# A change to a kernel

A Trainium2 kernel in Tile. Each change is traced through the code before it is run; then its result is given, and at the end why.

## The inputs

From the reference program:

~~~python
D_MODEL = 1024
BATCH = 1
SEQ = 2048
DEPTH = 1
GRID_W = 64
ROPE_THETA = 10000.0
Q_BLOCK = 128
EPS = 1e-6
MLA_HEADS = 8
Q_LORA = 384
KV_LORA = 256
MLA_NOPE = 64
MLA_ROPE = 32
MLA_V = 64
MLA_QK = MLA_NOPE + MLA_ROPE
GQA_HEADS = 8
GQA_KV_HEADS = 2
GQA_HD = 64
IN_SPLITS = (Q_LORA, KV_LORA, MLA_ROPE, GQA_HEADS * GQA_HD, GQA_KV_HEADS * GQA_HD, GQA_KV_HEADS * GQA_HD)
IN_WIDTH = sum(IN_SPLITS)
MLA_OUT = MLA_HEADS * MLA_V
GQA_OUT = GQA_HEADS * GQA_HD
MIX_WIDTH = MLA_OUT + GQA_OUT
D_FF = int(math.ceil((8 * D_MODEL / 3) / 256) * 256)
kernel_name = "hybrid_mla_gqa_axial_encoder_block"
_drawn_inputs = setup_inputs
def setup_inputs(seed: int = 0) -> dict:
    key = jax.random.key(seed)
    ks = jax.random.split(key, 20)
    L = DEPTH
    def w(k, shape, fan_in):
        return jax.random.normal(k, shape, jnp.float32) * (fan_in ** -0.5)
    def gain(k, n):
        return 1.0 + 0.02 * jax.random.normal(k, (L, n), jnp.float32)
    return {
        "x": jax.random.normal(ks[0], (BATCH, SEQ, D_MODEL), jnp.float32),
        "norm1_g": gain(ks[1], D_MODEL),
        "w_in": w(ks[2], (L, D_MODEL, IN_WIDTH), D_MODEL),
        "q_a_norm_g": gain(ks[3], Q_LORA),
        "w_q_b": w(ks[4], (L, Q_LORA, MLA_HEADS * MLA_QK), Q_LORA),
        "kv_a_norm_g": gain(ks[5], KV_LORA),
        "w_kv_b": w(ks[6], (L, KV_LORA, MLA_HEADS * (MLA_NOPE + MLA_V)), KV_LORA),
        "mla_q_norm_g": gain(ks[7], MLA_QK),
        "mla_k_norm_g": gain(ks[8], MLA_QK),
        "gqa_q_norm_g": gain(ks[9], GQA_HD),
        "gqa_k_norm_g": gain(ks[10], GQA_HD),
        "mla_out_norm_g": gain(ks[11], MLA_OUT),
        "gqa_out_norm_g": gain(ks[12], GQA_OUT),
        "w_o": w(ks[13], (L, MIX_WIDTH, D_MODEL), MIX_WIDTH),
        "norm2_g": gain(ks[14], D_MODEL),
        "w_gate": w(ks[15], (L, D_MODEL, D_FF), D_MODEL),
        "w_up": w(ks[16], (L, D_MODEL, D_FF), D_MODEL),
        "w_down": w(ks[17], (L, D_FF, D_MODEL), D_FF),
    }
def setup_inputs(seed=0):
    import zlib
    import numpy as np
    out = dict(_drawn_inputs(seed))
    spreads = {}
    factors = {'q_a_norm_g': 5.767,
     'kv_a_norm_g': 2.945,
     'mla_q_norm_g': 5.577,
     'mla_k_norm_g': 4.836,
     'gqa_q_norm_g': 4.744,
     'gqa_k_norm_g': 4.756,
     'mla_out_norm_g': 5.149,
     'gqa_out_norm_g': 5.424,
     'norm2_g': 5.124}
    for name, (base, spread) in spreads.items():
        noise = np.random.default_rng([zlib.crc32(name.encode()), seed]).standard_normal(out[name].shape)
        drawn = base * np.exp(spread * noise) if base else spread * noise
        out[name] = __import__('jax').numpy.asarray(drawn.astype(out[name].dtype))
    for name, factor in factors.items():
        out[name] = (out[name] * factor).astype(out[name].dtype)
    return out
~~~

## The kernel

This version passes the check below. Parts that the changes do not touch are left out, as marked.

~~~python
import math
from contextlib import ExitStack
import numpy as np
import concourse.bass as bass
import concourse.tile as tile
from concourse import mybir
from concourse.masks import make_identity
from concourse._compat import with_exitstack
F32 = mybir.dt.float32
F32R = mybir.dt.float32r
BF16 = mybir.dt.bfloat16
AF = mybir.ActivationFunctionType
# ... lines 13 to 16 left out
P = 128
S = 2048
NT = S // P
D = 1024
KD = D // P
QL, KVL, ROPE, NOPE, QK, VD = 384, 256, 32, 64, 96, 64
H = 8
HD = 64
GKV = 2
# ... lines 26 to 30 left out
TAB = 2 * HD + 2 * ROPE
VW = 130
CH = 512
NCH = S // CH
def _bc(ap, axis, shape):
    return ap.unsqueeze(axis).to_broadcast(shape)
@with_exitstack
def hybrid_block_kernel(
    ctx: ExitStack,
    tc: tile.TileContext,
    x, norm1_g, w_in, q_a_norm_g, w_q_b, kv_a_norm_g, w_kv_b,
# ... lines 42 to 44 left out
):
# ... lines 46 to 48 left out
    w_in, w_q_b, w_kv_b, w_o = w_in[0], w_q_b[0], w_kv_b[0], w_o[0]
    w_gate, w_up, w_down = w_gate[0], w_up[0], w_down[0]
    dram = ctx.enter_context(tc.tile_pool(name="dram", bufs=1, space=DRAM))
    const = ctx.enter_context(tc.tile_pool(name="const", bufs=1))
    d_qh = dram.tile([H, QK, S], F32, name="d_qh")
    d_ql = dram.tile([H, QK, S], F32, name="d_ql")
    d_kh = dram.tile([H, QK, S], F32, name="d_kh")
    d_kl = dram.tile([H, QK, S], F32, name="d_kl")
    d_gqh = dram.tile([H, HD, S], F32, name="d_gqh")
    d_gql = dram.tile([H, HD, S], F32, name="d_gql")
    d_gkh = dram.tile([GKV, HD, S], F32, name="d_gkh")
    d_gkl = dram.tile([GKV, HD, S], F32, name="d_gkl")
    d_v = dram.tile([H + GKV, P, NT, VW], F32, name="d_v")
    d_one = dram.tile([1, S], F32, name="d_one")
    d_x1 = dram.tile([NT, P, D], F32, name="d_x1")
    d_h = dram.tile([NCH, P, KD, CH], F32, name="d_h")
    d_s = dram.tile([2, 7, P, KD // 2, CH], F32, name="d_s")
# ... lines 66 to 74 left out
    def pst(tag=None):
        uid[0] += 1
        if "a" in pools:
            return pools["a"].tile([P, CH], F32, tag="pa", name=f"pa_{uid[0]}")
        if tag is None:
            tag = TURN[turn[0] % len(TURN)]
            turn[0] += 1
        return pools["b"].tile([P, CH], F32, tag=tag, name=f"{tag}_{uid[0]}", bufs=BANKS[tag])
    def store(dst, src):
        nc.sync.dma_start(dst, src.bitcast(F32))
    def fetch(dst, src):
        nc.sync.dma_start(dst.bitcast(F32), src)
    NG = 23
    C_QA, C_KVA, C_MO, C_GO, C_N2, C_Q, C_K, C_IN = 0, 3, 5, 9, 13, 21, 22, 23
    grow1 = const.tile([KD, P], F32, name="grow1")
    grow = const.tile([NG, P], F32, name="grow")
    gcol = const.tile([P, NG + KD], F32, name="gcol")
    grq = const.tile([P, ROPE], F32, name="grq")
    grk = const.tile([P, ROPE], F32, name="grk")
    ggq = const.tile([P, HD], F32, name="ggq")
    ggk = const.tile([P, HD], F32, name="ggk")
# ... lines 96 to 98 left out
    nc.vector.memset(grow, 1.0)
    def load_gains():
        for g, c, n in ((q_a_norm_g, C_QA, 3), (kv_a_norm_g, C_KVA, 2), (mla_out_norm_g, C_MO, 4),
                        (gqa_out_norm_g, C_GO, 4), (norm2_g, C_N2, 8)):
            nc.sync.dma_start(grow[c:c + n, :], g.rearrange("o (k p) -> (o k) p", p=P))
        nc.sync.dma_start(grow[C_Q:C_Q + 1, 0:NOPE], mla_q_norm_g[:, 0:NOPE])
        nc.sync.dma_start(grow[C_K:C_K + 1, 0:NOPE], mla_k_norm_g[:, 0:NOPE])
        nc.sync.dma_start(grq, mla_q_norm_g[0, NOPE:QK].partition_broadcast(P))
        nc.sync.dma_start(grk, mla_k_norm_g[0, NOPE:QK].partition_broadcast(P))
    small = ctx.enter_context(tc.tile_pool(name="small", bufs=4))
    def rstd(dst, src, n):
# ... lines 110 to 113 left out
        nc.vector.tensor_scalar(out=v, in0=src, scalar1=1.0 / n, scalar2=EPS,
                                op0=ALU.mult, op1=ALU.add)
        nc.scalar.activation(out=t, in_=v, func=AF.Sqrt)
        nc.vector.reciprocal(dst, t)
        nc.vector.tensor_tensor(out=v, in0=v, in1=dst, op=ALU.mult)
        nc.vector.scalar_tensor_tensor(out=t, in0=v, scalar=-0.5, in1=dst, op0=ALU.mult, op1=ALU.mult)
        nc.vector.scalar_tensor_tensor(out=dst, in0=t, scalar=1.5, in1=dst, op0=ALU.add, op1=ALU.mult)
    def split_w(hi, lo, raw, col):
        nc.scalar.activation(out=hi, in_=raw, func=AF.Copy, scale=gcol[:, col:col + 1])
        nc.vector.scalar_tensor_tensor(out=lo, in0=raw, scalar=gcol[:, col:col + 1], in1=hi,
                                       op0=ALU.mult, op1=ALU.subtract)
    def mm3(dst, ah, al, bh, bl, first, last):
        nc.tensor.matmul(dst, ah, bh, start=first, stop=False)
        nc.tensor.matmul(dst, ah, bl, start=False, stop=False)
        nc.tensor.matmul(dst, al, bh, start=False, stop=last)
    def transpose_split(hi, lo, src, n):
        for b0 in range(0, n, 4):
            m = min(4, n - b0)
            tp = pst()
            for j in range(m):
                nc.tensor.transpose(tp[:, j * P:(j + 1) * P], src[:, (b0 + j) * P:(b0 + j + 1) * P], ident)
            hv = hi[:, b0:b0 + m, :].rearrange("p a b -> p (a b)")
            lv = lo[:, b0:b0 + m, :].rearrange("p a b -> p (a b)")
            nc.scalar.copy(hv, tp[:, 0:m * P])
            nc.vector.tensor_tensor(out=lv, in0=tp[:, 0:m * P], in1=hv, op=ALU.subtract)
    a_in, a_rest, a_ps = ExitStack(), ExitStack(), ExitStack()
    awi = a_in.enter_context(tc.tile_pool(name="awi", bufs=1))
    aw = a_rest.enter_context(tc.tile_pool(name="aw", bufs=1, side="right"))
    a1 = a_rest.enter_context(tc.tile_pool(name="a1", bufs=1, side="right"))
    a2 = a_rest.enter_context(tc.tile_pool(name="a2", bufs=2, side="right"))
    pools["a"] = a_ps.enter_context(tc.tile_pool(name="pa", bufs=8, space=PSUM))
    def gain_cols(src, c, n):
        gps = pst()
        nc.tensor.transpose(gps[:, 0:n], src, ident[:n, :n])
        nc.vector.tensor_copy(gcol[:, c:c + n], gps[:, 0:n])
    WIN = 1440
    wih = [awi.tile([P, WIN], F32R, name=f"wih{k}") for k in range(KD)]
    wil = [awi.tile([P, WIN], F32R, name=f"wil{k}") for k in range(KD)]
    wqh = [aw.tile([P, H * QK], F32R, name=f"wqh{k}") for k in range(3)]
    wql = [aw.tile([P, H * QK], F32R, name=f"wql{k}") for k in range(3)]
    wkh = [aw.tile([P, H * P], F32R, name=f"wkh{k}") for k in range(2)]
    wkl = [aw.tile([P, H * P], F32R, name=f"wkl{k}") for k in range(2)]
    slots = (("stg", a2), ("qst0", a1), ("stg", a2), ("qst1", a1), ("kst0", a1), ("kst1", a1))
    slot = [0]
    def load_w(w, k, cuts, hi, lo, col):
        for c0, c1 in cuts:
            tag, pool = slots[slot[0] % len(slots)]
            slot[0] += 1
            raw = pool.tile([P, c1 - c0], F32, tag=tag, name=f"raw_{col}_{k}_{c0}")
            nc.sync.dma_start(raw, w[k * P:(k + 1) * P, c0:c1])
            split_w(hi[:, c0:c1], lo[:, c0:c1], raw, col)
    st = {}
    def a_load(t):
        d = st[t] = {}
        d["x"] = xt = a2.tile([P, D], F32, tag="x", name=f"x_{t}")
        nc.sync.dma_start(xt, x[t * P:(t + 1) * P, :])
    def a_tab(t):
# ... lines 171 to 203 stand in the diff
                                     accum_out=ss[:, 3:4])
    def a_scal1(t):
        d = st[t]
        d["r"] = r = a2.tile([P, 8], F32, tag="r", name=f"r_{t}", bufs=3)
        rstd(r[:, 0:1], d["ss"][:, 0:1], D)
        nc.vector.tensor_tensor(out=r[:, 1:2], in0=r[:, 0:1], in1=r[:, 0:1], op=ALU.mult)
        tab = d["tab"]
        for nm, g in (("tq", ggq), ("tk", ggk)):
            d[nm] = tg = a2.tile([P, 2 * HD], F32, tag=nm, name=f"{nm}_{t}")
            nc.gpsimd.tensor_tensor(out=tg[:, 0:HD], in0=tab[:, 0:HD], in1=g, op=ALU.mult)
            tv = tg[:, HD:].rearrange("p (a f n) -> p a f n", a=2, f=2)
            sv = tab[:, HD:2 * HD].rearrange("p (a f n) -> p a f n", a=2, f=2)
            gv = g.rearrange("p (a f n) -> p a f n", a=2, f=2)
            for f in range(2):
                nc.gpsimd.tensor_tensor(out=tv[:, :, f, :], in0=sv[:, :, f, :], in1=gv[:, :, 1 - f, :], op=ALU.mult)
    def a_scal2(t):
        d = st[t]
        ss, r = d["ss"], d["r"]
        nc.vector.tensor_scalar(out=r[:, 2:5], in0=ss[:, 1:4], scalar1=r[:, 1:2], scalar2=None,
                                op0=ALU.mult)
        rstd(r[:, 5:6], r[:, 2:3], QL)
        rstd(r[:, 6:7], r[:, 3:4], KVL)
        nc.vector.tensor_scalar(out=r[:, 5:7], in0=r[:, 5:7], scalar1=r[:, 0:1], scalar2=None,
                                op0=ALU.mult)
        d["r2"] = r2 = a2.tile([P, 2], F32, tag="r2", name=f"r2_{t}", bufs=3)
        nc.vector.tensor_tensor(out=r2, in0=r[:, 5:7], in1=r[:, 5:7], op=ALU.mult)
    def rope(dst, src, cc, sn, nh, dim, nm, eng=None):
        eng = eng or nc.gpsimd
        t1 = a1.tile([P, H, HD], F32, tag="t1", name=f"t1_{nm}")
        t2 = a1.tile([P, H, HD], F32, tag="t2", name=f"t2_{nm}")
        n = dim // 4
        shp = [P, nh, dim]
        eng.tensor_tensor(out=t1[:, 0:nh, 0:dim], in0=src, in1=_bc(cc, 1, shp), op=ALU.mult)
        sv = src.rearrange("p h (a f n) -> p h a f n", a=2, f=2)
        tv = t2[:, 0:nh, 0:dim].rearrange("p h (a f n) -> p h a f n", a=2, f=2)
        nv = sn.rearrange("p (a f n) -> p a f n", a=2, f=2)
        for f in range(2):
            nc.gpsimd.tensor_tensor(out=tv[:, :, :, f, :], in0=sv[:, :, :, 1 - f, :],
                                    in1=_bc(nv[:, :, f, :], 1, [P, nh, 2, n]), op=ALU.mult)
        eng.tensor_tensor(out=dst, in0=t1[:, 0:nh, 0:dim], in1=t2[:, 0:nh, 0:dim], op=ALU.add)
    def head_sums(dst, src, nh, dim, nm):
        junk = a1.tile([P, D], F32, tag="junk", name=f"jh_{nm}")
        jv = junk[:, 0:nh * dim].rearrange("p (h d) -> p h d", d=dim)
        nc.scalar.activation(out=jv, in_=src, func=AF.Square)
        nc.vector.tensor_reduce(out=dst, in_=jv, axis=AX.X, op=ALU.add)
# ... lines 249 to 256 stand in the diff
        head_sums(hs[:, 0:H], qv, H, HD, f"gq{t}")
        head_sums(hs[:, H:H + GKV], kv, GKV, HD, f"gk{t}")
        nc.vector.tensor_scalar(out=hs, in0=hs, scalar1=r[:, 1:2], scalar2=None, op0=ALU.mult)
        rstd(hs, hs, HD)
        nc.vector.tensor_scalar(out=hs, in0=hs, scalar1=r[:, 0:1], scalar2=None, op0=ALU.mult)
        nc.vector.tensor_tensor(out=gqo, in0=qv, in1=_bc(hs[:, 0:H], 2, [P, H, HD]), op=ALU.mult)
# ... lines 263 to 290 stand in the diff
        for j in range(2):
            hsl = slice(j * nh, (j + 1) * nh)
            pt = pst()
            for k in range(3):
                mm3(pt[:, 0:nh * QK], d["ch"][:, k, :], d["cl"][:, k, :],
                    wqh[k][:, j * nh * QK:(j + 1) * nh * QK], wql[k][:, j * nh * QK:(j + 1) * nh * QK],
                    k == 0, k == 2)
            qv = pt[:, 0:nh * QK].rearrange("p (h d) -> p h d", d=QK)
            head_sums(hs[:, 0, hsl], qv, nh, QK, f"q{t}_{j}")
            nc.vector.tensor_scalar(out=hs[:, 0, hsl], in0=hs[:, 0, hsl], scalar1=r2[:, 0:1],
                                    scalar2=None, op0=ALU.mult)
            rstd(hs[:, 0, hsl], hs[:, 0, hsl], QK)
            nc.vector.tensor_scalar(out=hs[:, 0, hsl], in0=hs[:, 0, hsl], scalar1=r[:, 5:6],
# ... lines 304 to 309 stand in the diff
            for k in range(2):
                mm3(pt, d["ch"][:, 3 + k, :], d["cl"][:, 3 + k, :],
                    wkh[k][:, j * CH:(j + 1) * CH], wkl[k][:, j * CH:(j + 1) * CH], k == 0, k == 1)
            kv = pt.rearrange("p (h d) -> p h d", d=P)
            kn, vv = kv[:, :, 0:NOPE], kv[:, :, NOPE:P]
            head_sums(hs[:, 1, hsl], kn, nh, NOPE, f"k{t}_{j}")
            nc.vector.tensor_scalar(out=hs[:, 1, hsl], in0=hs[:, 1, hsl], scalar1=r2[:, 1:2],
                                    scalar2=r[:, 4:5], op0=ALU.mult, op1=ALU.add)
            rstd(hs[:, 1, hsl], hs[:, 1, hsl], QK)
            nc.vector.tensor_scalar(out=rn[:, 0, hsl], in0=hs[:, 1, hsl], scalar1=r[:, 6:7],
                                    scalar2=None, op0=ALU.mult)
            nc.vector.tensor_scalar(out=rn[:, 1, hsl], in0=hs[:, 1, hsl], scalar1=r[:, 0:1],
                                    scalar2=None, op0=ALU.mult)
            nc.vector.tensor_tensor(out=ko[:, hsl, 0:NOPE], in0=kn,
                                    in1=_bc(rn[:, 0, hsl], 2, [P, nh, NOPE]), op=ALU.mult)
            nc.scalar.activation(out=vst[:, hsl, VD:P], in_=vv, func=AF.Copy, scale=r[:, 6:7])
            nc.vector.scalar_tensor_tensor(out=vst[:, hsl, 0:VD], in0=vv, scalar=r[:, 6:7],
# ... lines 327 to 335 stand in the diff
            store(d_v[0:H, :, t, :].rearrange("h p c -> p h c"), vst[:, 0:H])
    def a_t4m(t, which="qk"):
        d = st.pop(t) if which[-1] == "k" else st[t]
        tok = slice(t * P, (t + 1) * P)
        for nm, src, col, dh, dl in (("q", d["qo"], C_Q, d_qh, d_ql), ("k", d["ko"], C_K, d_kh, d_kl)):
            if nm not in which:
                continue
            hi = a1.tile([QK, H, P], F32R, tag=f"{nm}st0", name=f"{nm}sh_{t}")
            lo = a1.tile([QK, H, P], F32R, tag=f"{nm}st1", name=f"{nm}sl_{t}")
            g = gcol[0:QK, col:col + 1]
            for b0 in range(0, H, 4):
                tp = pst()
                for j in range(4):
                    nc.tensor.transpose(tp[0:QK, j * P:(j + 1) * P], src[:, b0 + j, :], ident)
                hv = hi[:, b0:b0 + 4, :].rearrange("p a b -> p (a b)")
                lv = lo[:, b0:b0 + 4, :].rearrange("p a b -> p (a b)")
                nc.scalar.activation(out=hv, in_=tp[0:QK, :], func=AF.Copy, scale=g)
                nc.vector.scalar_tensor_tensor(out=lv, in0=tp[0:QK, :], scalar=g, in1=hv,
                                               op0=ALU.mult, op1=ALU.subtract)
            store(dh[:, :, tok].rearrange("h p s -> p h s"), hi)
            store(dl[:, :, tok].rearrange("h p s -> p h s"), lo)
    def a_t4g(t):
        d = st[t]
        tok = slice(t * P, (t + 1) * P)
        hi = a1.tile([P, 5, P], F32R, tag="gst0", name=f"gsh_{t}")
        lo = a1.tile([P, 5, P], F32R, tag="gst1", name=f"gsl_{t}")
        tp = pst()
        gq = d["gqo"].rearrange("p h d -> p (h d)")
        for j in range(4):
            nc.tensor.transpose(tp[:, j * P:(j + 1) * P], gq[:, j * P:(j + 1) * P], ident)
        nc.scalar.copy(hi[:, 0:4, :].rearrange("p a b -> p (a b)"), tp)
        nc.vector.tensor_tensor(out=lo[:, 0:4, :].rearrange("p a b -> p (a b)"), in0=tp,
                                in1=hi[:, 0:4, :].rearrange("p a b -> p (a b)"), op=ALU.subtract)
        tk = pst()
        nc.tensor.transpose(tk[:, 0:P], d["gko"].rearrange("p h d -> p (h d)"), ident)
        nc.scalar.copy(hi[:, 4, :], tk[:, 0:P])
        nc.vector.tensor_tensor(out=lo[:, 4, :], in0=tk[:, 0:P], in1=hi[:, 4, :], op=ALU.subtract)
        for tl, dq, dk in ((hi, d_gqh, d_gkh), (lo, d_gql, d_gkl)):
# ... lines 374 to 419 stand in the diff
    bs = b_stack.enter_context(tc.tile_pool(name="bs", reuse_waits="tile", bufs=2))
    UN = NT // 2
    QHB, QLB = 3, 2
    EXB, PHB, PLB = 3, 5, 6
    AHEAD = 24
    EARLY = 12
    HEADAT = 12
    GQA = dict(
        S=-1.6, E=-0.05, C=0.6, B=1.2, Cq=0.85, Bp=1.9, A=1.4, M=1.7, R=0.65, Sh=1.6, Sc=1.9, px=5.45,
        py=7.45, X=0.6, Y=0.75, Z=0.7, T=3.6, D=1.49,
        dx=[0.0, -0.5, -0.5, -0.5, -0.3, 0.0, -0.3, -0.6, -0.6, -0.35, -0.35, -0.35, -0.35, 0.4, 0.4, -0.1],
        dy=[0.6, 0.55, 0.35, 0.35, 0.35, 0.35, 0.35, 0.35, 0.35, 0.35, 0.1, 0.1, 0.1, 0.1, 0.1, 0.1],
        sums=[3, 4])
    MLA = dict(
        S=-1.75, E=-0.05, C=0.7, B=1.4, Cq=0.8, Bp=1.4, A=1.35, M=-4.1, R=0.5, Sh=1.6, Sc=1.2, px=5.9,
        py=7.35, X=1.0, Y=1.1, Z=0.75, T=3.85, D=2.1,
# ... lines 436 to 440 left out
    TOTAL = CHUNKS * NT
    WOAT = (TOTAL - 60, TOTAL - 40, TOTAL + 2, TOTAL + 4)
    heads, shared, late, late_v = {}, {}, [], []
    def load_head(n):
        h = ORDER[n]
        hd = heads[n] = {"mla": h < H, "col": h * VD}
        todo = []
        if h < H:
            hd["kh"] = kh = op.tile([QK + 1, S], F32R, tag="op0", name=f"kh_{h}")
            hd["kl"] = kl = op.tile([QK, S], F32R, tag="op1", name=f"kl_{h}")
            todo += [(kh[0:QK, :], d_kh[h]), (kl, d_kl[h])]
            one = kh[QK:QK + 1, :]
            vi = h
        else:
            g = h - H
            vi = H + g // (H // GKV)
# ... lines 457 to 459 left out
            else:
                hd["kk"] = kk = op.tile([P, S], F32R, tag="op0", name=f"kk_{h}")
                hd["k1"] = k1 = op.tile([HD + 1, S], F32R, tag="op1", name=f"k1_{h}")
                e = vi - H
                todo += [(kk[0:HD, :], d_gkh[e]), (kk[HD:P, :], d_gkl[e]), (k1[0:HD, :], d_gkh[e])]
                one = k1[HD:HD + 1, :]
        if n == 0:
            cut = S - 2 * P
            for dst, src in todo:
                fetch(dst[:, 0:cut], src[:, 0:cut])
            late.extend((dst[:, cut:S], src[:, cut:S]) for dst, src in todo)
        else:
            for dst, src in todo:
                fetch(dst, src)
        if one is not None:
            fetch(one, d_one)
            hd["v"] = v = op.tile([P, NT, VW], F32R, tag="opv", name=f"v_{h}")
            if n == 0:
                late_v.append((v, d_v[vi]))
            else:
                fetch(v, d_v[vi])
# ... lines 481 to 483 left out
    def load_q(u, lo):
        n, c = divmod(u, NCH)
        h = ORDER[n]
        cs = slice(c * CH, (c + 1) * CH)
        if lo:
            ql = bs.tile([QK, CH], F32R, tag="ql", name=f"ql_{u}", bufs=QLB)
# ... lines 490 to 492 left out
            else:
                fetch(ql[0:HD, :], d_gql[h - H, :, cs])
        else:
            qh = bs.tile([P, CH], F32R, tag="qh", name=f"qh_{u}", bufs=QHB)
            qs[u, 0] = qh
            if h < H:
                fetch(qh[0:QK, :], d_qh[h, :, cs])
            else:
                fetch(qh[0:HD, :], d_gqh[h - H, :, cs])
                fetch(qh[HD:P, :], d_gqh[h - H, :, cs])
# ... lines 503 to 511 left out
    def block(m):
        u, r = divmod(m, NT)
        return (u, r % 4, r // 4) if u == 0 else (u, r // 4, r % 4)
    def max_mm(m):
        u, qt, kc = block(m)
        hd = heads[u // NCH]
        if m % NT == 0:
# ... lines 519 to 521 left out
        qt_ = slice(qt * P, (qt + 1) * P)
        ks = slice(kc * CH, (kc + 1) * CH)
        pms[m] = pm = pst("mx")
        if hd["mla"]:
            nc.tensor.matmul(pm, qh[0:QK, qt_], hd["kh"][0:QK, ks], start=True, stop=True)
        else:
            nc.tensor.matmul(pm, qh[:, qt_], hd["kk"][:, ks], start=True, stop=True)
# ... lines 529 to 534 left out
    def shift_mm(u):
        pcs[u] = pc = pst("mx")
        nc.tensor.transpose(pc[0:4, 0:P], cms.pop(u)[1], ident)
    def shift_row(u):
        cr = bs.tile([4, P], F32R, tag="cr", name=f"cr_{u}")
        nc.scalar.activation(out=cr, in_=pcs.pop(u)[0:4, 0:P], func=AF.Copy, scale=-1.0)
        dst = qs[u, 0][QK:QK + 1, :] if mla(u) else qs[u, 1][HD:HD + 1, :]
        nc.scalar.dma_start(dst.bitcast(F32).rearrange("o (a b) -> o a b", a=4), cr.bitcast(F32))
    def score(g):
        u, kt = divmod(g, NT)
        hd = heads[u // NCH]
        qh, ql = qs[u, 0], qs[u, 1]
        ks = slice(kt * P, (kt + 1) * P)
        scs[g] = ps = pst("sc")
        if hd["mla"]:
            nc.tensor.matmul(ps, hd["kh"][0:QK, ks], ql, start=True, stop=False)
            nc.tensor.matmul(ps, hd["kl"][:, ks], qh[0:QK, :], start=False, stop=False)
            nc.tensor.matmul(ps, hd["kh"][:, ks], qh[0:QK + 1, :], start=False, stop=True)
        else:
            nc.tensor.matmul(ps, hd["kk"][:, ks], qh, start=True, stop=False)
            nc.tensor.matmul(ps, hd["k1"][:, ks], ql[0:HD + 1, :], start=False, stop=True)
    def expo(g):
# ... lines 557 to 562 left out
        nc.scalar.activation(out=out, in_=scs.pop(g) if row_sum(i) else out, func=AF.Exp,
                             scale=(QK if mla(g // NT) else HD) ** -0.5)
    def part(tiles, tag, i, bufs):
        if i not in tiles:
            tiles[i] = bw.tile([P, 2, CH], F32R, tag=tag, name=f"{tag}_{i}", bufs=bufs)
        return tiles[i]
    def high(g):
        i, e = divmod(g, 2)
        nc.scalar.copy(part(phs, "ph", i, PHB)[:, e], scs[g])
    def low(g):
        i, e = divmod(g, 2)
        nc.vector.tensor_tensor(out=part(pls, "pl", i, PLB)[:, e], in0=scs.pop(g), in1=phs[i][:, e],
                                op=ALU.subtract)
    def high_unit(i):
        nc.scalar.copy(part(phs, "ph", i, PHB), exs[i])
    def low_unit(i):
        nc.gpsimd.tensor_tensor(out=part(pls, "pl", i, PLB), in0=exs.pop(i), in1=phs[i], op=ALU.subtract)
    def add(i):
# ... lines 581 to 584 left out
        elif isinstance(accs[u], tuple):
# ... lines 586 to 591 left out
        if all(row_sum(k) for k in range(i + 1, (u + 1) * UN)):
            acc = accs[u][0]
            nc.gpsimd.tensor_tensor(out=acc[:, 0], in0=acc[:, 0], in1=acc[:, 1], op=ALU.add)
    def pv_high(g):
        u, kt = divmod(g, NT)
        if kt == 0:
            pxs[u] = pst("px")
        v = heads[u // NCH]["v"]
        nc.tensor.matmul(pxs[u], v[:, kt, 0:P], phs[g // 2][:, g % 2], start=kt == 0, stop=kt == NT - 1)
    def pv_low(g):
        u, kt = divmod(g, NT)
        i, e = divmod(g, 2)
        if kt == 0:
            pys[u] = pst("py")
        v, py = heads[u // NCH]["v"], pys[u][0:VD + 1, :]
        if row_sum(i):
            nc.tensor.matmul(py, tail1, phs[i][:, e], start=False, stop=False)
        nc.tensor.matmul(py, v[:, kt, VD:P + 1], pls[i][:, e], start=kt == 0, stop=kt == NT - 1)
# ... lines 610 to 620 left out
    def out_mm(u):
        o65 = o65s.pop(u)
        acc = accs.pop(u)[0]
        pts[u] = pt = pst("mx")
        pv = pt.rearrange("p (a b) -> p a b", b=P)
        for j in range(4):
            js = slice(j * P, (j + 1) * P)
            nc.tensor.transpose(pv[:, j, 0:VD + 1], o65[:, js], ident[0:VD + 1, 0:VD + 1])
            nc.tensor.matmul(pv[:, j, VD + 2:VD + 3], acc[:, 0, js], ones, start=True, stop=True)
    def out_div(u):
# ... lines 631 to 637 left out
        nc.vector.tensor_tensor(out=o_sb[c][:, :, col:col + VD], in0=pv[:, :, 0:VD],
                                in1=rd.to_broadcast([P, 4, VD]), op=ALU.mult)
    wo = []
    raws = {}
    def load_wo(k):
        raws[k] = raw = (bw if k < 4 else cw).tile([P, D], F32, tag="ex" if k < 4 else "raw", name=f"wr_{k}",
                                                   bufs=EXB if k < 4 else 2)
        nc.sync.dma_start(raw, w_o[k * P:(k + 1) * P, :])
    def split_wo(k):
        wt = (op if k < 4 else gp).tile([P, 2, D], F32R, tag=f"op{k % 2}", name=f"wo_{k}")
        wo.append(wt)
        split_w(wt[:, 0], wt[:, 1], raws.pop(k), C_MO + k)
    cst = {}
    def c_mix(t):
        d = cst[t] = {}
        ms = op.tile([P, 2, KD, P], F32R, tag="opv", name=f"ms_{t}")
        d["mh"], d["ml"] = ms[:, 0], ms[:, 1]
        transpose_split(d["mh"], d["ml"], o_sb[t // 4][:, t % 4, :], KD)
    t = NT - 1
    load_head(0)
    for u in range(QHB - 1):
# ... lines 659 to 670 stand in the diff
    a_ps.close()
    del pools["a"]
    pools["b"] = ctx.enter_context(tc.tile_pool(name="pb", reuse_waits="tile", bufs=1, space=PSUM))
    a_t4m(t)
    a_rest.close()
    os_ = ctx.enter_context(tc.tile_pool(name="os", reuse_waits="tile", bufs=4, side="right"))
    o_sb = [os_.tile([P, 4, D], F32, tag="o", name=f"o_{c}") for c in range(NCH)]
    b0 = b_stack.enter_context(tc.tile_pool(name="b0", reuse_waits="tile", bufs=1))
    bw = b_stack.enter_context(tc.tile_pool(name="bw", reuse_waits="tile", bufs=2))
    ones = b0.tile([P, 1], F32, name="ones")
    nc.gpsimd.memset(ones, 1.0)
    tail1 = b0.tile([P, VD + 1], F32R, name="tail1")
    nc.gpsimd.memset(tail1[:, 0:VD].bitcast(F32), 0.0)
    nc.gpsimd.memset(tail1[:, VD:VD + 1].bitcast(F32), 1.0)
    xs_ = [b0.tile([VD + 1, CH], F32, name=f"xs{i}") for i in range(2)]
# ... lines 686 to 688 left out
    def at(key, fn, *args):
        key = max(key, latest.get(fn, key))
        latest[fn] = key
        ops.append((key, len(ops), fn, args))
        return key
    for g in range(TOTAL):
        u, kt = divmod(g, NT)
# ... lines 696 to 703 left out
        elif g % 2 == 1:
# ... lines 705 to 708 left out
        if kt == NT - 1:
# ... lines 710 to 713 left out
            at(k + q["D"], out_div, u)
    for m in range(EARLY, TOTAL):
        u = m // NT
# ... lines 717 to 720 left out
        if m % NT == NT - 1:
            k = at(k + q["Sh"], shift_mm, u)
            at(k + q["Sc"], shift_row, u)
    for n in range(1, len(ORDER)):
        at((n - 1) * NCH * NT + HEADAT if n > 1 else -99, load_head, n)
    for u in range(CHUNKS):
        if u >= QHB - 1:
            at(NT * (u - QHB + 1) + 1.2, load_q, u, 0)
        if u >= QLB - 1:
            at(NT * (u - QLB + 1) + 1.2, load_q, u, 1)
# ... lines 731 to 733 left out
    ops.sort(key=lambda o: (round(o[0], 4), o[1]))
    engines = mybir.EngineType
    with tc.manual_schedule(engines={engines.PE, engines.Activation, engines.DVE, engines.Pool}):
        for _, _, fn, args in ops:
# ... lines 738 to 741 left out
    HK = KD // 2
# ... lines 743 to 754 left out
    def load_h(T):
        for kh in range(2):
            hraw[T, kh] = hr = os_.tile([P, HK, 2, CH], F32, tag="o", name=f"hr_{T}_{kh}")
# ... lines 758 to 760 left out
    def token_sum(T, i, q):
        early[i] = acc = fw.tile([P, CH], F32, tag="ss", name=f"ss_{T}_{i}_{q}")
        block_sum(nc.gpsimd, acc, RSUM[i], lambda blk: hraw[T, blk // 2][:, q, blk % 2, :], early)
        nc.sync.dma_start(d_s[T, i - 1, :, q, :], acc)
    fw = ctx.enter_context(tc.tile_pool(name="fw", reuse_waits="tile", bufs=2, side="right"))
    cw = c_stack.enter_context(tc.tile_pool(name="cw", reuse_waits="tile", bufs=2))
    for k in range(4, KD):
        load_wo(k)
        split_wo(k)
    with tc.tile_pool(name="c1", reuse_waits="tile", bufs=1) as c1:
        gn2 = c1.tile([P, D], F32, name="gn2")
        nc.sync.dma_start(gn2, norm2_g[0].partition_broadcast(P))
        def c_stat(t):
            d = cst[t]
            o = o_sb[t // 4][:, t % 4, :]
            d["ss"] = ss = c1.tile([P, 4], F32, tag="css", name=f"css_{t}", bufs=4)
            junk = c1.tile([P, CH], F32, tag="cj", name=f"cj_{t}")
            for g in range(2):
                nc.scalar.activation(out=junk, in_=o[:, g * CH:(g + 1) * CH], func=AF.Square,
                                     accum_out=ss[:, g:g + 1])
            rstd(ss[:, 0:2], ss[:, 0:2], CH)
            d["x1"] = c1.tile([P, D], F32, tag="x1", name=f"x1_{t}", bufs=2)
            nc.sync.dma_start(d["x1"], x[t * P:(t + 1) * P, :])
        def c_proj(t):
            d = cst[t]
            x1, ss = d["x1"], d["ss"]
            for g in range(2):
                for n in range(2):
                    cs = slice(n * CH, (n + 1) * CH)
                    pt = pst()
                    for k in range(4 * g, 4 * g + 4):
                        mm3(pt, d["mh"][:, k, :], d["ml"][:, k, :], wo[k][:, 0, cs], wo[k][:, 1, cs],
                            k == 4 * g, k == 4 * g + 3)
                    nc.vector.scalar_tensor_tensor(out=x1[:, cs], in0=pt, scalar=ss[:, g:g + 1], in1=x1[:, cs],
                                                   op0=ALU.mult, op1=ALU.add)
            nc.sync.dma_start(d_x1[t], x1)
            h2 = o_sb[t // 4][:, t % 4, :]
            nc.scalar.activation(out=h2, in_=x1, func=AF.Square, accum_out=ss[:, 2:3])
            rstd(ss[:, 3:4], ss[:, 2:3], D)
            nc.vector.scalar_tensor_tensor(out=h2, in0=x1, scalar=ss[:, 3:4], in1=gn2,
                                           op0=ALU.mult, op1=ALU.mult)
            d["h2"] = h2
        def c_h2(t):
            d = cst.pop(t)
            hs = fw.tile([P, KD, P], F32, tag="hs", name=f"hs_{t}", bufs=1)
            for b0 in (0, 4):
                tp = pst()
                for j in range(4):
                    nc.tensor.transpose(tp[:, j * P:(j + 1) * P], d["h2"][:, (b0 + j) * P:(b0 + j + 1) * P], ident)
                nc.scalar.copy(hs[:, b0:b0 + 4, :].rearrange("p a b -> p (a b)"), tp)
            b, o = divmod(t * P, CH)
            nc.sync.dma_start(d_h[b, :, :, o:o + P], hs)
        c_stat(0)
        for t in range(NT):
            if t + 1 < NT:
# ... lines 816 to 820 left out
            if t == NT // 2:
                load_h(0)
            elif t > NT // 2 and t - NT // 2 - 1 < HK:
                for i in (5, 6, 4, 7):
                    token_sum(0, i, t - NT // 2 - 1)
    c_stack.close()
    cp = ctx.enter_context(tc.tile_pool(name="cp", reuse_waits="tile", bufs=11, side="right"))
    with tc.tile_pool(name="gu", reuse_waits="tile", bufs=1) as gu:
        bop, raws, cs = {}, {}, {}
        def tokens_operand(T, i):
# ... lines 831 to 837 left out
            st_ = os_.tile([P, HK, CH], F32, tag="o", name=f"hs_{T}_{i}")
# ... lines 839 to 845 left out
        def load_gu(j, nm, T):
            w = w_gate if nm == "g" else w_up
            raws[nm] = raw = fw.tile([P, 2, KD, P], F32, tag="raw", name=f"r{nm}_{T}_{j}")
# ... lines 849 to 852 left out
        def product(T, j, nm, i):
            raw = raws[nm]
            def block(blk):
                return raw[:, blk // 2, (blk % 2) * HK:(blk % 2 + 1) * HK, :]
            eng = nc.gpsimd if nm == "g" else nc.vector
            ah = fw.tile([P, HK, P], F32R, tag="ah", name=f"ah_{nm}{T}_{j}_{i}", bufs=5)
# ... lines 859 to 876 left out
            def c(n):
                if (nm, n) not in cs:
                    cs[nm, n] = cp.tile([P, CH], F32, tag="c", name=f"c{nm}_{T}_{j}_{n}")
# ... lines 880 to 921 left out
            early[i] = acc = fw.tile([P, CH], F32, tag="ss", name=f"ws_{k}_{i}")
# ... lines 923 to 926 left out
        for half, ks in zip(asides, (range(HALF), range(HALF, NP))):
# ... lines 928 to 960 left out
    with tc.tile_pool(name="dg", reuse_waits="tile", bufs=6) as dg:
# ... lines 962 to 1067 left out
~~~

## The check

Each version is built for the chip and then run in the instruction-level simulator with its race detector on. The run must end, and the outputs must be finite and agree with the reference within bounds. A version can fail by a data race, a semaphore race, a deadlock, NaN or inf, wrong values, a read of memory that it has not written, or a refusal by the build. The simulator fills memory that was never written with NaN and refuses most reads of bytes that still belong to an earlier tile. Tile gives a tile its slot at its first write; tiles of one tag take their slots in the order in which the code first writes them, while other ready work may be reordered; a deadlock over slots is found when the kernel is built.

## Change 1, to the kernel above

~~~diff
--- before.py
+++ after.py
@@ -171,33 +171,40 @@
         d = st[t]
         d["tab"] = tab = a2.tile([P, TAB], F32, tag="tab", name=f"tab_{t}", bufs=3)
         nc.sync.dma_start(tab, rope_tab[t * P:(t + 1) * P, :])
-    def a_t1(t):
+    def a_t1(t, part):
         d = st[t]
-        d["ss"] = ss = a2.tile([P, 4], F32, tag="ss", name=f"ss_{t}", bufs=3)
-        junk = a1.tile([P, D], F32, tag="junk", name=f"jx_{t}")
-        nc.scalar.activation(out=junk, in_=d["x"], func=AF.Square, accum_out=ss[:, 0:1])
-        d["xh"] = a1.tile([P, KD, P], F32R, tag="xh", name=f"xh_{t}", bufs=2)
-        d["xl"] = a1.tile([P, KD, P], F32R, tag="xl", name=f"xl_{t}", bufs=2)
-        transpose_split(d["xh"], d["xl"], d["x"], KD)
+        if part == 0:
+            d["ss"] = ss = a2.tile([P, 4], F32, tag="ss", name=f"ss_{t}", bufs=3)
+            junk = a1.tile([P, D], F32, tag="junk", name=f"jx_{t}")
+            nc.scalar.activation(out=junk, in_=d["x"], func=AF.Square, accum_out=ss[:, 0:1])
+            d["xh"] = a1.tile([P, KD, P], F32R, tag="xh", name=f"xh_{t}", bufs=2)
+            d["xl"] = a1.tile([P, KD, P], F32R, tag="xl", name=f"xl_{t}", bufs=2)
+        ks = slice(4 * part, 4 * part + 4)
+        transpose_split(d["xh"][:, ks], d["xl"][:, ks], d["x"][:, 4 * part * P:(4 * part + 4) * P], 4)
     P_GQA = (("pg", 672, 512), ("pv", 1184, 256))
     P_MLA = (("pc", 0, 384), ("pk", 384, 288))
-    def a_p(t, chunks):
-        d = st[t]
-        ss = d["ss"]
-        for nm, c0, n in chunks:
-            d[nm] = pt = pst()
-            for k in range(KD):
-                mm3(pt[:, 0:n], d["xh"][:, k, :], d["xl"][:, k, :],
-                    wih[k][:, c0:c0 + n], wil[k][:, c0:c0 + n], k == 0, k == KD - 1)
+    def a_p(ts, chunks):
+        for t in ts:
+            for nm, c0, n in chunks:
+                st[t][nm] = pst()
+        todo = [(k, t, c) for t in ts for c in chunks for k in range(KD)]
+        if len(ts) > 1:
+            todo.sort(key=lambda e: e[0])
+        for k, t, (nm, c0, n) in todo:
+            d = st[t]
+            mm3(d[nm][:, 0:n], d["xh"][:, k, :], d["xl"][:, k, :],
+                wih[k][:, c0:c0 + n], wil[k][:, c0:c0 + n], k == 0, k == KD - 1)
+            if k < KD - 1 or nm not in ("pc", "pk"):
+                continue
+            ss, pt = d["ss"], d[nm]
+            junk = a1.tile([P, D], F32, tag="junk", name=f"j{nm}_{t}")
             if nm == "pc":
                 d["craw"] = craw = a2.tile([P, 672], F32, tag="craw", name=f"craw_{t}")
                 nc.vector.tensor_copy(craw[:, 0:384], pt[:, 0:384])
-                junk = a1.tile([P, D], F32, tag="junk", name=f"jc_{t}")
                 nc.scalar.activation(out=junk[:, 0:QL], in_=pt[:, 0:QL], func=AF.Square,
                                      accum_out=ss[:, 1:2])
-            elif nm == "pk":
-                nc.vector.tensor_copy(craw[:, 384:672], pt[:, 0:288])
-                junk = a1.tile([P, D], F32, tag="junk", name=f"jk_{t}")
+            else:
+                nc.vector.tensor_copy(d["craw"][:, 384:672], pt[:, 0:288])
                 nc.scalar.activation(out=junk[:, 0:KVL], in_=pt[:, 0:KVL], func=AF.Square,
                                      accum_out=ss[:, 2:3])
                 nc.scalar.activation(out=junk[:, KVL:288], in_=pt[:, KVL:288], func=AF.Square,
@@ -249,8 +256,8 @@
     def a_gqa(t, eng=None):
         d = st[t]
         r = d["r"]
-        d["gqo"] = gqo = a1.tile([P, H, HD], F32, tag="gqo", name=f"gqo_{t}")
-        d["gko"] = gko = a1.tile([P, GKV, HD], F32, tag="gko", name=f"gko_{t}")
+        d["gqo"] = gqo = a1.tile([P, H, HD], F32, tag="gqo", name=f"gqo_{t}", bufs=2)
+        d["gko"] = gko = a1.tile([P, GKV, HD], F32, tag="gko", name=f"gko_{t}", bufs=2)
         hs = a2.tile([P, H + GKV], F32, tag="hs", name=f"hs_{t}")
         qv = d["pg"].rearrange("p (h d) -> p h d", d=HD)
         kv = d["pv"][:, 0:P].rearrange("p (h d) -> p h d", d=HD)
@@ -263,28 +270,30 @@
         nc.vector.tensor_tensor(out=gko, in0=kv, in1=_bc(hs[:, H:H + GKV], 2, [P, GKV, HD]), op=ALU.mult)
         rope(gko, gko, d["tk"][:, 0:HD], d["tk"][:, HD:], GKV, HD, f"gk{t}", eng)
         rope(gqo, gqo, d["tq"][:, 0:HD], d["tq"][:, HD:], H, HD, f"gq{t}", eng)
+    def a_gv(t):
+        d = st[t]
+        r = d["r"]
         d["vst"] = vst = a2.tile([P, H + GKV, VW], F32R, tag="stg", name=f"vst_{t}")
         nc.gpsimd.memset(vst[:, :, P:VW].bitcast(F32), 1.0)
         gv = d["pv"][:, P:2 * P].rearrange("p (h d) -> p h d", d=VD)
         nc.scalar.activation(out=vst[:, H:, VD:P], in_=gv, func=AF.Copy, scale=r[:, 0:1])
         nc.vector.scalar_tensor_tensor(out=vst[:, H:, 0:VD], in0=gv, scalar=r[:, 0:1],
                                        in1=vst[:, H:, VD:P], op0=ALU.mult, op1=ALU.subtract)
-        if t == NT - 1:
-            store(d_v[H:, :, t, :].rearrange("h p c -> p h c"), vst[:, H:])
     def a_t3(t):
         d = st[t]
         d["ch"] = a1.tile([P, 5, P], F32R, tag="ch", name=f"ch_{t}")
         d["cl"] = a1.tile([P, 5, P], F32R, tag="cl", name=f"cl_{t}")
         transpose_split(d["ch"], d["cl"], d["craw"], 5)
-    def a_qkv(t):
+    def a_q(t):
         d = st[t]
-        tab, r, r2, vst = d["tab"], d["r"], d["r2"], d["vst"]
+        tab, r, r2 = d["tab"], d["r"], d["r2"]
         cc, sn = tab[:, 2 * HD:2 * HD + ROPE], tab[:, 2 * HD + ROPE:TAB]
         d["qo"] = qo = a1.tile([P, H, QK], F32, tag="qo", name=f"qo_{t}")
         d["ko"] = ko = a1.tile([P, H, QK], F32, tag="ko", name=f"ko_{t}")
         hs = a2.tile([P, 2, H], F32, tag="hm", name=f"hm_{t}")
         rn = a2.tile([P, 2, H], F32, tag="rn", name=f"rn_{t}")
-        kp = a2.tile([P, 1, ROPE], F32, tag="kp", name=f"kp_{t}")
+        d["hm"], d["rn"] = hs, rn
+        d["kp"] = kp = a2.tile([P, 1, ROPE], F32, tag="kp", name=f"kp_{t}")
         nc.gpsimd.tensor_tensor(out=kp[:, 0, :], in0=d["craw"][:, 640:672], in1=grk, op=ALU.mult)
         rope(kp, kp, cc, sn, 1, ROPE, f"kp{t}")
         nh = H // 2
@@ -304,6 +313,13 @@
                                     scalar2=None, op0=ALU.mult)
             nc.vector.tensor_tensor(out=qo[:, hsl, :], in0=qv, in1=_bc(hs[:, 0, hsl], 2, [P, nh, QK]),
                                     op=ALU.mult)
+        nc.gpsimd.tensor_tensor(out=qo[:, :, NOPE:QK], in0=qo[:, :, NOPE:QK],
+                                in1=_bc(grq, 1, [P, H, ROPE]), op=ALU.mult)
+        rope(qo[:, :, NOPE:QK], qo[:, :, NOPE:QK], cc, sn, H, ROPE, f"q{t}")
+    def a_kv(t):
+        d = st[t]
+        r, r2, vst, hs, rn, kp, ko = (d[nm] for nm in ("r", "r2", "vst", "hm", "rn", "kp", "ko"))
+        nh = H // 2
         for j in range(2):
             hsl = slice(j * nh, (j + 1) * nh)
             pt = pst()
@@ -327,9 +343,6 @@
                                            in1=vst[:, hsl, VD:P], op0=ALU.mult, op1=ALU.subtract)
         nc.gpsimd.tensor_tensor(out=ko[:, :, NOPE:QK], in0=kp.to_broadcast([P, H, ROPE]),
                                 in1=_bc(rn[:, 1, :], 2, [P, H, ROPE]), op=ALU.mult)
-        nc.gpsimd.tensor_tensor(out=qo[:, :, NOPE:QK], in0=qo[:, :, NOPE:QK],
-                                in1=_bc(grq, 1, [P, H, ROPE]), op=ALU.mult)
-        rope(qo[:, :, NOPE:QK], qo[:, :, NOPE:QK], cc, sn, H, ROPE, f"q{t}")
         if t < NT - 1:
             store(d_v[:, :, t, :].rearrange("h p c -> p h c"), vst)
         else:
@@ -374,46 +387,90 @@
             for e in range(2):
                 store(dq[e::2, :, tok].rearrange("h p s -> p h s"), tl[e * HD:(e + 1) * HD, 0:4, :])
                 store(dk[e, :, tok], tl[e * HD:(e + 1) * HD, 4, :])
+    def a_next(t):
+        if t < NT:
+            a_load(t)
+            a_tab(t)
+    def load_in(ks, cut):
+        for k in ks:
+            load_w(w_in, k, (cut,), wih[k], wil[k], C_IN + k)
+    CUT_GQA, CUT_MLA = (672, WIN), (0, 672)
     a_load(0)
-    a_t1(0)
+    for part in range(2):
+        a_t1(0, part)
     gain_cols(grow1, C_IN, KD)
-    for k in range(KD):
-        load_w(w_in, k, ((672, WIN),), wih[k], wil[k], C_IN + k)
-    a_tab(0)
-    a_scal1(0)
+    load_in((0,), CUT_GQA)
     a_load(1)
-    for k in range(KD):
-        load_w(w_in, k, ((0, 672),), wih[k], wil[k], C_IN + k)
+    load_in((1,), CUT_GQA)
+    for part in range(2):
+        a_t1(1, part)
+    load_in(range(2, KD), CUT_GQA)
+    for t in range(2):
+        a_tab(t)
+        a_scal1(t)
+    a_p((0, 1), P_GQA)
+    load_in(range(KD), CUT_MLA)
     load_gains()
-    a_tab(1)
     one = a1.tile([1, D], F32, tag="junk", name="one")
     nc.gpsimd.memset(one, 1.0)
     for e in range(2):
         nc.scalar.dma_start(d_one[:, e * D:(e + 1) * D], one)
-    for t in range(NT):
-        a_p(t, P_GQA)
-        a_gqa(t, nc.vector if t == NT - 1 else None)
-        if t > 0:
-            a_qkv(t - 1)
-        a_p(t, P_MLA)
-        if t == 0:
-            gain_cols(grow, 0, NG)
-            for k in range(3):
-                load_w(w_q_b, k, ((0, H * QK),), wqh[k], wql[k], C_QA + k)
-            for k in range(2):
-                load_w(w_kv_b, k, ((0, H * P),), wkh[k], wkl[k], C_KVA + k)
+    for t in range(2):
+        a_gqa(t)
+        a_gv(t)
+    a_next(2)
+    a_p((0, 1), P_MLA)
+    gain_cols(grow, 0, NG)
+    for k in range(3):
+        load_w(w_q_b, k, ((0, H * QK),), wqh[k], wql[k], C_QA + k)
+    for k in range(2):
+        load_w(w_kv_b, k, ((0, H * P),), wkh[k], wkl[k], C_KVA + k)
+    for t in range(2):
         a_scal2(t)
-        if t == NT - 1:
-            break
-        a_t1(t + 1)
-        a_scal1(t + 1)
-        if t + 2 < NT:
-            a_load(t + 2)
-            a_tab(t + 2)
-        a_t3(t)
-        if t > 0:
-            a_t4m(t - 1)
         a_t4g(t)
+    a_t1(2, 0)
+    a_t3(0)
+    a_t1(2, 1)
+    a_scal1(2)
+    a_q(0)
+    a_kv(0)
+    a_t4m(0, "q")
+    LAST = NT - 1
+    for t in range(2, LAST):
+        a_next(t + 1)
+        a_p((t,), P_GQA[:1])
+        a_t3(t - 1)
+        a_t4m(t - 2, "k")
+        a_p((t,), P_GQA[1:])
+        a_gqa(t)
+        a_gv(t)
+        a_t1(t + 1, 0)
+        if t == LAST - 1:
+            a_t1(LAST, 1)
+            a_scal1(LAST)
+            a_p((LAST,), P_GQA)
+            a_gqa(LAST)
+        a_q(t - 1)
+        if t < LAST - 1:
+            a_t1(t + 1, 1)
+            a_scal1(t + 1)
+        a_kv(t - 1)
+        a_p((t,), P_MLA[:1])
+        a_t4g(t)
+        a_p((t,), P_MLA[1:])
+        a_scal2(t)
+        a_t4m(t - 1, "q")
+    a_t3(LAST - 1)
+    a_p((LAST,), P_MLA[:1])
+    a_t4g(LAST)
+    a_t4m(LAST - 2, "k")
+    a_gv(LAST)
+    store(d_v[H:, :, LAST, :].rearrange("h p c -> p h c"), st[LAST]["vst"][:, H:])
+    a_p((LAST,), P_MLA[1:])
+    a_scal2(LAST)
+    a_q(LAST - 1)
+    a_kv(LAST - 1)
+    a_t3(LAST)
     a_in.close()
     c_stack, b_stack = ExitStack(), ExitStack()
     op = c_stack.enter_context(tc.tile_pool(name="op", reuse_waits="tile", bufs=2))
@@ -659,12 +716,11 @@
         load_q(u, 0)
     for u in range(QLB - 1):
         load_q(u, 1)
-    a_t4g(t)
-    a_t4m(t - 1)
-    a_t3(t)
     for dst, src in late + late_v:
         fetch(dst, src)
-    a_qkv(t)
+    a_q(t)
+    a_t4m(t - 1)
+    a_kv(t)
     for m in range(EARLY):
         max_mm(m)
         max_reduce(m)
~~~

### Trace

**Step 1. The diff, hunk by hunk.**
- `a_t1(t, part)`: tags `ss`, `junk`, `xh`, `xl`; the split is done in two halves of four slices.
- `a_p(ts, chunks)`: several tiles at once, k-outer when two; PSUM tag `pa`; tags `craw`, `junk`.
- `a_gqa`: `gqo`, `gko` get `bufs=2`. `a_gv` is split off and holds `vst`, tag `stg`. The last store of GQA V moves out.
- `a_qkv` becomes `a_q` and `a_kv`; `hm`, `rn`, `kp` pass through `st`. Q rotation moves into `a_q`.
- The driver is rewritten: a prologue for tiles 0 and 1, a loop over 2..14, a tail for 15.
- Tail after `a_in.close()`: `a_q(t)`, `a_t4m(t - 1)`, `a_kv(t)`.

**Step 2. Halved `a_t1`.** For part 0, `ks` = 0:4 and the source is `x[:, 0:512]`. For part 1, `ks` = 4:8 and the source is `x[:, 512:1024]`. Inside `transpose_split`, n = 4, so there is one bank per call, and `hi[:, 0:4, :]` indexes the sliced view. All eight slices are written before any `a_p` reads them: tile 0 and tile 1 run both parts before `a_p((0, 1), P_GQA)`. Tile t+1 gets part 0 and then part 1 before the next trip, and tile 15 gets part 1 ahead of its own `a_p`. Coverage is complete.

**Step 3. Interleaved accumulation.** Do two open groups clear each other's bits? `st[t][nm] = pst()` gives each group a full [128, 512] fp32 tile, which is one 2 KiB bank. For tiles 0 and 1 with `P_GQA` that makes four banks of eight. The stable sort keeps pg0, pv0, pg1, pv1 at each k, with `start` only at k = 0. The Trainium skill's PSUM page confines a clear to the bank written, so distinct banks keep the sums apart. For `P_MLA`, `craw` is created at pc, k = 7, and `d["craw"]` is read at pk, k = 7, which the sort places later. Both pass.

**Step 4. Names across the split.** `a_kv` reads `hm`, `rn`, `kp`, `ko`, all set in `a_q` of the same t, and `vst`, set in `a_gv`. Order: a_gv(0) precedes a_q(0) and a_kv(0). In trip t, `a_q(t - 1)` and `a_kv(t - 1)` follow `a_gv(t - 1)` of the previous trip. For 15, `a_gv(LAST)` precedes the final `a_kv`. `st.pop` happens when `which` ends in "k": tiles 0..12 in trips 2..14, tile 13 in the tail, tile 14 by `a_t4m(t - 1)`, tile 15 by `a_t4m(t)`. The "q" halves cover 0, then 1..13. Each is popped once, after its last use.

**Step 5. Which slots the weight loads use.** `slots` is stg, qst0, stg, qst1, kst0, kst1, and `slot[0]` counts calls with one cut each. GQA loads: 1 + 1 + 6 = 8 calls, numbers 0..7. MLA loads: 8 calls, 8..15. Then `w_q_b` takes 16, 17, 18: modulo 6 these are 4, 5, 0, so kst0, kst1, stg. `w_kv_b` takes 19, 20: modulo 6 these are 1, 2, so qst0, stg. Two of the late raws therefore need `stg`: w_q_b k = 2 and w_kv_b k = 1.

**Step 6. Who holds `stg` by then?** `a2` has `bufs=2`, and neither the raw nor `vst` overrides it. Before those loads the new code runs:
`for t in range(2): a_gqa(t); a_gv(t)`.
Each `a_gv` makes a `vst` with `tag="stg"` and first writes it with `nc.gpsimd.memset(vst[:, :, P:VW]...)`. The raws of calls 0..15 are freed by their own `split_w`, so vst_0 and vst_1 can enter. They then own both slots.

When does vst_0 leave? Its last access is `store(d_v[:, :, t, :]..., vst)` in `a_kv(0)`. Before that, `a_kv(0)` writes `vst[:, hsl, VD:P]` from `pt`, and `pt` comes from `for k in range(2): mm3(pt, ..., wkh[k]..., wkl[k]...)`. So it needs wkh[1] and wkl[1].

**Step 7. Closing the ring.** wkh[1] is written by `split_w` from the raw of call 20, tag `stg`. That raw is first written after the raw of call 18 and after vst_0 and vst_1, by the tag's code order. Call 18's raw needs vst_0 or vst_1 released. vst_0 waits for wkh[1]. vst_1 waits for `a_kv(1)`, which needs the same wkh[1]. Hence raw 18 → vst_0 store → wkh[1] → raw 20 → raw 18.

Could reordering escape it? Other ready work may move, but first writes of one tag keep code order, so call 20's raw cannot pass vst_1. Could a different slot serve? The tag has two slots only.

The old driver is the check on this reading. There call 18 and call 20 had the same numbers, but only `a_gqa(0)` had run, so one slot held vst_0 and the other passed call 18's raw and then call 20's. The second resident `vst` is the difference.

**Step 8. Other tags, briefly.** `gqo` with two buffers: in trip 14, gqo_14 is still to be read by `a_t4g(14)` while `a_gqa(15)` writes gqo_15; two slots suffice. `stg` in the steady loop: vst_t is taken while vst_{t-1} is live, and vst_{t-1} is stored by `a_kv(t - 1)` in that trip, so two suffice there. `qo` at the end: `a_q(15)` is written before `a_t4m(14)` in code, but of the `qo` and `ko` tiles `a_t4m(14)` reads only qo_14 and ko_14, and it needs banks, of which a_q(15) holds at most two. No ring there.

**Step 9. Space.** The growth is one more gqo (2048 B) and one more gko (512 B), 2560 B per partition. Part of the constants is left out, so a total cannot be formed; a small chance of a refusal stays.

**Step 10. Forecast.** The ring over `stg` depends on no timing: it exists on every schedule that keeps the tag's write order, and no data race or value fault is reached before it. The build's scheduler should find vst_0, vst_1 and the raws of `w_q_b` k = 2 and `w_kv_b` k = 1 waiting on each other. A space refusal is merely possible. A deadlock is expected.

Verdict before the run: it deadlocks (chance of passing: 3 in 100).

### Result

The version deadlocked.

~~~text
DeadlockException: Deadlock detected!
Tile raw_2_2_0_602 (needed by I-603, InstDMACopy from kernel.py::163) is waiting for a slot of tag 'stg' of pool 'a2' (bufs=2); all of that tag's slots are held by vst_0_430, vst_1_467.
Tile tab_3_883 (needed by I-884, InstDMACopy from kernel.py::173) is waiting for a slot of tag 'tab' of pool 'a2' (bufs=3); all of that tag's slots are held by tab_0_212, tab_1_232, tab_2_473.
Tile x_5_1667 (needed by I-1668, InstDMACopy from kernel.py::169) is waiting for a slot of tag 'x' of pool 'a2' (bufs=2); all of that tag's slots are held by x_3_881, x_4_1274.
If the tiles on a line above must be live at the same time, raise bufs= for their tag or give some of them another tag.
  line 1120, in kernel: with tile.TileContext(nc) as tc:
~~~

## Trying a fix

Steps 6 and 7 found this fault. The message's first line is their ring: raw_2_2_0_602, call 18 (col C_QA + 2, k = 2), waits for `stg` while vst_0_430 and vst_1_467 hold its two slots. A repair must let calls 18 and 20 precede both `vst` tiles; no extra slot is then needed.

~~~diff
--- before.py
+++ after.py
@@ -418,5 +418,4 @@
     for t in range(2):
         a_gqa(t)
-        a_gv(t)
     a_next(2)
     a_p((0, 1), P_MLA)
@@ -428,4 +427,5 @@
     for t in range(2):
         a_scal2(t)
+        a_gv(t)
         a_t4g(t)
     a_t1(2, 0)
~~~

All weight raws now enter `stg` before vst_0 and vst_1, and their own `split_w` releases them. The price is that pv_0 and pv_1 stay in PSUM longer: with four MLA banks and one for `gain_cols` that is seven of eight. Both `vst` tiles still precede `a_q(0)` and `a_kv(0)`. The waits on tab_3 and x_5 should fall with the ring. Left over are the uncounted SBUF total, and the final `a_q(15)` ahead of `a_t4m(14)` with one `qo` slot. Chance of passing: 82 in 100.

The patched version passed the check.

The run confirms that moving both `a_gv` calls behind the weight loads cures the deadlock without an extra slot; the patched version was not run on a chip. The change stays whole. It gives up issuing `a_gv` before the MLA products, and pv_0 and pv_1 hold their banks longer. "All weight raws now enter `stg`" is too wide: of the 21 calls, eight do. "Must let calls 18 and 20 precede both `vst` tiles" is too strict: in the old driver both calls came after vst_0, and the one free slot was enough. Both doubts left in the forecast, SBUF space and `qo`, did not come true.

## Why change 1 failed

The deciding rule is the stated Tile rule that tiles of one tag are first written in code order, applied to a tag with two slots. When every slot is held by a tile whose release needs data from a later tile of the same tag that is still waiting for a slot, none of them ever leaves. The old driver had run only `a_gqa(0)` before these loads, so one slot stayed free and the raws passed through it in turn. The lines about `tab_3` and `x_5` are followers of the stall: they went with the ring.

On a chip. The build stops while the instructions are being ordered, so no program exists and nothing reaches a chip.

The trace in hindsight. The forecast was right. Steps 5 to 7 decided it, and they hold; the link through wkh[1] comes from the code, not from the message. The patched version keeps the larger `gqo` and `gko`, so the space doubt of step 9, whose total rested on left-out lines, is settled. It also keeps the interleaved groups and the late `a_t4m(t - 1)`, so the closings in steps 3 and 8 hold. Step 4 has a slip for trip 2: `a_gv(1)` stands in the prologue, not in a previous trip; the order that the step needs is the same.

To carry over. When a driver is reordered so that more long-lived tiles exist before a staged load, count the live holders of each tag the load rotates through, and check whether holders whose release depends on the data that load brings can fill all of the tag's slots.
